# A change to a kernel

A Trainium2 kernel in Tile. Each change is traced through the code before it is run; then its result is given, and at the end why.

## The inputs

From the reference program:

~~~python
D_MODEL = 1024
BATCH = 1
SEQ = 512
DEPTH = 2
GRID_W = 64
CTX_LEN = 256
HEAD_DIM = 64
N_HEADS_A = 8
N_KV_A = 2
N_HEADS_B = 8
N_KV_B = 2
BRANCH_WIDTH = 512
CONV_K = 3
WINDOW = 128
Q_BLOCK = 128
N_BRANCH = 3
N_EXPERTS = 16
EXPERT_HIDDEN = 1024
CAPACITY_FACTOR = 2
ROPE_BASE = 10000.0
EPS = 1e-6
NEG_INF = -1e30
KV_A = N_KV_A * HEAD_DIM
KV_B = N_KV_B * HEAD_DIM
KV_END = 2 * KV_A + 2 * KV_B
OFF_QA = KV_END
OFF_QB = OFF_QA + N_HEADS_A * HEAD_DIM
OFF_CONV = OFF_QB + N_HEADS_B * HEAD_DIM
OFF_GATE = OFF_CONV + 3 * BRANCH_WIDTH
PROJ_WIDTH = OFF_GATE + N_BRANCH * D_MODEL
DEPTH_2 = 1
A_HEAD_DIM = 64
A_HEADS_PER_GROUP = 4
A_GROUPS = ((128, 1), (512, 4), (2048, 16))
A_HEADS = A_HEADS_PER_GROUP * len(A_GROUPS)
A_WIDTH = A_HEADS * A_HEAD_DIM
A_OUT = A_HEADS_PER_GROUP * A_HEAD_DIM
A_ROT_DIM = A_HEAD_DIM // 4
A_ROPE_THETA = 500000.0
B_HEADS = 8
B_NOPE = 64
B_ROPE = 32
B_QK = B_NOPE + B_ROPE
B_V = 64
B_Q_RANK = 512
B_KV_RANK = 256
B_ROPE_THETA = 10000.0
def setup_inputs(seed=0):
    out = dict(first_inputs(seed))
    for name, value in second_inputs(seed + 1).items():
        if name != "x":
            out[name + "_2"] = value
    return out
def setup_inputs(seed=0):
    import zlib
    import numpy as np
    out = dict(_drawn_inputs(seed))
    spreads = {}
    factors = {'g_mix': 3.532,
     'g_ffn': 4.627,
     'qg_a': 8.0,
     'kg_a': 8.0,
     'qg_b': 8.0,
     'kg_b': 8.0,
     'sink_b': 8.0,
     'b_gate_2': 64.0,
     'mla_q_norm_2': 22.68,
     'norm_mix_pre_2': 6.072,
     'mla_kv_norm_2': 8.0,
     'w_o_a_2': 3.127,
     'norm_mix_post_2': 8.0,
     'norm_mlp_pre_2': 8.0,
     'norm_mlp_post_2': 21.702}
    for name, (base, spread) in spreads.items():
        noise = np.random.default_rng([zlib.crc32(name.encode()), seed]).standard_normal(out[name].shape)
        drawn = base * np.exp(spread * noise) if base else spread * noise
        out[name] = __import__('jax').numpy.asarray(drawn.astype(out[name].dtype))
    for name, factor in factors.items():
        out[name] = (out[name] * factor).astype(out[name].dtype)
    return out
~~~

## The kernel

This version passes the check below. Parts that the changes do not touch are left out, as marked.

~~~python
import itertools
from contextlib import ExitStack
import numpy as np
import concourse.bass as bass
import concourse.tile as tile
from concourse import mybir
F32 = mybir.dt.float32
F32R = mybir.dt.float32r
BF16 = mybir.dt.bfloat16
U32 = mybir.dt.uint32
AF = mybir.ActivationFunctionType
ALU = mybir.AluOpType
AX = mybir.AxisListType.X
PSUM = bass.MemoryType.PSUM
DRAM = bass.MemoryType.DRAM
D = 1024
KD = 8
TL = 512
TC = 256
NE = 16
EPS = 1e-6
MASKED = -(2.0 ** 100)
def shape_constants():
# ... lines 24 to 41 left out
    row, col = (n // 64).astype(f), (n % 64).astype(f)
# ... lines 43 to 53 left out
    lat = (r // 64) == (e % 2)
# ... lines 55 to 60 left out
class Kernel:
# ... lines 62 to 67 left out
    def mm3(self, ps, wh, wl, xh, xl, first, last, skip=False):
        mm = self.nc.tensor.matmul
        mm(ps, wh, xh, start=first, stop=False, skip_group_check=skip)
        mm(ps, wh, xl, start=False, stop=False, skip_group_check=skip)
        mm(ps, wl, xh, start=False, stop=last, skip_group_check=skip)
# ... lines 73 to 118 left out
        ps = [self.pd.tile([128, 512], F32, name="d", tag="d") for _ in range(min(n, self.nd))]
        return ps + [self.po.tile([128, 512], F32, name="o", tag="o") for _ in range(n - len(ps))]
    def tm(self, W, nk, c0, ncol, xh, xl, T, consume, arriving=False, pairs=False):
        nt = T // 128
        per = 1024 // ncol
        chunks = [(ch, min(per, nk - ch)) for ch in range(0, nk, per)]
        def product(t, ps, ch, ck, h, l, only=None):
# ... lines 126 to 210 left out
    def spread(self, r, T, tag="oj"):
        nc = self.nc
        ps = self.pt.tile([128, 512], F32, name="rps", tag="t")
        for t in range(T // 128):
            dg = self.sp.tile([128, 128], F32, name="diag", tag="diag", bufs=2)
# ... lines 216 to 222 left out
    def norm(self, x, nk, T, n):
        nc = self.nc
        acc = None
# ... lines 226 to 232 left out
        nt = T // 128
        ps = self.pt.tile([128, 512], F32, name="nps", tag="t")
# ... lines 235 to 242 left out
    def norm_split(self, x, nk, T, A, B, h, l, r=None, rows=None):
# ... lines 244 to 267 left out
        acc = None
# ... lines 269 to 275 left out
        ps = self.pt.tile([128, 512], F32, name="nps", tag="t")
# ... lines 277 to 280 left out
        ps = self.pt.tile([128, 512], F32, name="nps", tag="t")
        self.fold(ps, acc, slice(0, 4))
        self.rstd(r, ps[:, :4], D)
    def fold(self, ps, acc, columns=slice(0, 8)):
# ... lines 285 to 291 left out
        ps = self.pd.tile([128, 512], F32, name="cps", tag="d")
# ... lines 293 to 296 left out
    def constants(self):
        nc, A, cp = self.nc, self.A, self.cp
        self.ident = cp.tile([128, 128], F32, name="ident")
# ... lines 300 to 306 left out
        self.ones = cp.tile([128, 128], F32, name="ones")
# ... lines 308 to 429 left out
    def mcol(self, l, i, p):
        return self.mod[l][:, i, p * 8:p * 8 + 8]
    def load_transposed(self, src, T, dst, tok):
        nc = self.nc
        nt = T // 128
# ... lines 435 to 438 left out
        for t in range(nt):
            xt = tok[:, t]
            for hf in range(2):
# ... lines 442 to 446 left out
                pv = ps.rearrange("p (j f) -> p j f", j=4)
# ... lines 448 to 477 left out
        nc, tp = self.nc, self.tp
        shape = lambda a: a[:, :H * 128].rearrange("p (t h d) -> p t h d", t=2, d=64)
        sq, n = (shape(tp.tile([128, 512], F32, name=nm, tag="hn", bufs=4)) for nm in ("hsq", "hn"))
# ... lines 481 to 497 left out
    def kv_consume(self, gain, kT, V):
        nc = self.nc
        def consume(t, ps):
            raw = self.tp.tile([128, 512], F32, name="kvraw", tag="hn", bufs=4)
            nc.scalar.activation(raw, ps, AF.Copy)
            rv = raw.rearrange("p (t h d) -> p t h d", t=2, d=64)
            n = self.head_norm(rv[:, :, 0:2], 2, gain, t)
            khl = self.tp.tile([128, 4, 2, 2, 64], F32R, name="khl", tag="big", bufs=2)
            nb = n[:, :, None, :].to_broadcast([128, 4, 2, 64])
            nc.scalar.activation(khl[:, :, 0], nb, AF.Copy)
            nc.vector.tensor_sub(khl[:, :, 1], nb, khl[:, :, 0])
            for g in range(2):
                v = V[g][:, t:t + 2].rearrange("p t (a d) -> p t a d", d=64)
                nc.scalar.activation(v[:, :, g], rv[:, :, 2 + g], AF.Copy)
                nc.vector.tensor_sub(v[:, :, 1 - g], rv[:, :, 2 + g], v[:, :, g])
# ... lines 513 to 525 left out
    def q_consume(self, gain, qT):
        nc = self.nc
        def consume(t, ps):
            raw = self.tp.tile([128, 512], F32, name="qraw", tag="hn", bufs=4)
            nc.scalar.activation(raw, ps, AF.Copy)
            n = self.head_norm(raw.rearrange("p (t h d) -> p t h d", t=2, d=64), 4, gain, t)
            qhl = self.tp.tile([128, 8, 2, 64], F32R, name="qhl", tag="big", bufs=2)
# ... lines 533 to 544 left out
    def softmax_head(self, S, s0, s1, sink):
        nc = self.nc
        st = self.sp.tile([128, 4], F32, name="st", tag="st")
        nm, ls, es = st[:, 0:1], st[:, 1:2], st[:, 2:3]
        nc.vector.tensor_reduce(nm, S[:, s0:s1], axis=AX, op=ALU.max, negate=True)
# ... lines 550 to 557 left out
        nc.vector.tensor_scalar(p, p, ls, None, ALU.mult)
        return p
    def pv(self, probs, c, o, v, first, last):
        nc = self.nc
        pt = self.pt.tile([128, 512], F32, name="ppt", tag="t")
        for h in range(4):
            nc.tensor.transpose(pt[:, h * 128:h * 128 + 128], probs[h], self.ident)
# ... lines 565 to 568 left out
        def products():
            nc.tensor.matmul(o, v, ph, start=first, stop=False)
            nc.tensor.matmul(o, v, pl, start=False, stop=last)
        return products
    def join(self, o, g, oh, ol, os_):
        nc = self.nc
        m, c = slice(64 * g, 64 * g + 64), slice(64 - 64 * g, 128 - 64 * g)
# ... lines 576 to 581 left out
    def attend(self, i, g, qT, kT, V, ckT, cV, lat, sink, oh, ol):
# ... lines 583 to 587 left out
        qs = slice(i * 128, i * 128 + 128)
        probs = []
        for h in range(4):
# ... lines 591 to 596 left out
            if nl:
                ks = slice(tiles[0] * 128, tiles[0] * 128 + nl)
# ... lines 599 to 601 left out
                for n, (j, m) in enumerate(ms):
# ... lines 603 to 612 left out
        for c, v in enumerate(chunks):
            products = self.pv([p[:, c * 128:c * 128 + 128] for p in probs], c, o, v, c == 0, c == len(chunks) - 1)
# ... lines 615 to 621 left out
    def conv(self, l, xh, xl, T, oh, ol):
# ... lines 623 to 626 left out
        for hf in range(2):
# ... lines 628 to 631 left out
            def xin(j, ps):
                f = hf * 2 + j
# ... lines 634 to 638 left out
                nc.vector.tensor_scalar(a, u[:, 0:T], cw[:, f:f + 1], None, ALU.mult)
                nc.vector.scalar_tensor_tensor(a, u[:, 1:T + 1], cw[:, 4 + f:5 + f], a, ALU.mult, ALU.add)
                nc.vector.scalar_tensor_tensor(a, u[:, 2:T + 2], cw[:, 8 + f:9 + f], a, ALU.mult, ALU.add)
            def bgate(j, ps):
                f = hf * 2 + j
# ... lines 644 to 646 left out
            yield from self.fm(W, 8, off + 512 + hf * 256, 256, xh, xl, T, cgate)
            yield from self.fm(W, 8, off + 1024 + hf * 256, 256, xh, xl, T, xin)
            yield from self.fm(W, 8, off + hf * 256, 256, xh, xl, T, bgate)
    def branch(self, l, b, xh, xl, T, o, md, g0=0, g1=1024):
        nc = self.nc
        W, Wb = self.A["w_in"][l], self.A["w_branch"][l][b]
        for g in range(g0, g1, 256):
            keep = {}
            def gate(j, ps):
                keep[j] = self.tp.tile([128, T], F32, name="gt", tag="tmp", bufs=5)
                nc.scalar.activation(keep[j], ps, AF.Tanh, scale=0.5)
            def mix(j, ps):
                f = g // 128 + j
                m = keep[j]
                nc.vector.scalar_tensor_tensor(m, m, 1.0, ps, ALU.add, ALU.mult)
# ... lines 662 to 668 left out
    def last_gate(self, l, b, xh, xl, T, gd):
        def gate(j, ps):
            t = self.tp.tile([128, T], F32, name="gt", tag="tmp", bufs=5)
            self.nc.scalar.activation(t, ps, AF.Tanh, scale=0.5)
            self.nc.sync.dma_start(gd[:, j, :], t)
        return self.fm(self.A["w_in"][l], 8, 3072 + b * 1024, 1024, xh, xl, T, gate)
    def last_branch(self, l, b, T, o, gd, md, mh, ml):
        nc = self.nc
        def mix(j, ps):
# ... lines 678 to 681 left out
            nc.vector.scalar_tensor_tensor(m, m, 1.0, ps, ALU.add, ALU.mult)
# ... lines 683 to 685 left out
    def mixer(self, l, lat, x2, x_dram, md, gd, kvc, sink, xpool, h2d, row0, xL=None, others=None):
        nc = self.nc
        T = TL if lat else TC
        nt = T // 128
# ... lines 690 to 694 left out
        def kv_proj(y):
# ... lines 696 to 698 left out
            kT = [self.ap.tile([128, 2, T], F32R, name="kT", tag="kT", bufs=3) for _ in range(2)]
            V = [self.ap.tile([128, nt, 128], F32R, name="V", tag="V", bufs=3) for _ in range(2)]
# ... lines 701 to 711 left out
        def units(y, g, o):
            self.flush()
            qT, (kT, V) = kv["q", g], kv[y]
            tiles = [self.attend(t, g, qT, kT[g], V[g], kvc[y][0][g], kvc[y][1][g], lat, sink if y else None,
                                 o[:, 0], o[:, 1]) for t in range(nt)]
# ... lines 717 to 734 left out
        def attention():
            yield lambda: "front" in done
            for g in range(2):
                yield lambda: ("qa", g) in done
                yield from units(0, g, kv["a"])
                done.add(("a", g))
# ... lines 741 to 745 left out
        def dense():
# ... lines 747 to 750 left out
            if others is None:
                yield from q_proj(0, 0, gain)
                done.add(("qa", 0))
                yield from q_proj(0, 1, gain)
                done.add(("qa", 1))
                yield from ahead(2)
                done.add("front")
            else:
# ... lines 759 to 761 left out
                done.add(("qa", 0))
# ... lines 763 to 768 left out
                done.add("front")
# ... lines 770 to 772 left out
                done.add(("qa", 1))
# ... lines 774 to 784 left out
            done.add(("q", 0))
            yield from c(512, 1024)
            done.add("c")
            yield lambda: ("a", 1) in done
            yield from q_proj(1, 1, gain_b)
            done.add(("q", 1))
# ... lines 791 to 800 left out
        gt = self.sp.tile([128, 8], F32, name="gt1", tag="gt1")
        nc.vector.tensor_scalar(gt, self.mcol(l, i, 2), 0.5, None, ALU.mult)
        put, finish = self.ffn_input(l, lat, T, xn, h2d, row0)
        def residual(j, ps):
            xo = self.tp.tile([128, T], F32, name="xo", tag="tmp", bufs=5)
            nc.sync.dma_start(xo, x_dram[:, j, :])
            nc.vector.scalar_tensor_tensor(xn[:, j, :], ps, gt[:, j:j + 1], xo, ALU.mult, ALU.add)
            put(j)
        self.do(self.fm(self.A["w_out"][l], 8, 0, 1024, mh, ml, T, residual))
        finish()
        return xn
    def ffn_input(self, l, lat, T, x, h2d, row0):
        nc = self.nc
        i = 0 if lat else 1
        nt = T // 128
        A, B = self.mcol(l, i, 4), self.mcol(l, i, 3)
        u = self.op.tile([128, 8, T], F32, name="u", tag="o")
        w3 = self.tp.tile([128, 3, 8, NE], F32, name="wr", tag="hn", bufs=4)
        wr, wb = w3[:, 0], w3[:, 1:]
# ... lines 820 to 827 stand in the diff
                nc.vector.tensor_scalar(dg, self.ident, B[:, hf * 4 + j:hf * 4 + j + 1], None, ALU.mult)
                nc.tensor.matmul(pb[:, j * 128:j * 128 + 128], self.ones, dg, start=True, stop=True)
            nc.scalar.activation(row[hf], pb, AF.Copy)
        pb = self.pt.tile([128, 512], F32, name="bps", tag="t")
        nc.tensor.matmul(pb[:, :NE], self.ones, wb[:, 1, 0], start=True, stop=True)
        nc.vector.tensor_copy(wb[:, 1, 1], pb[:, :NE])
        acc = self.tp.tile([128, 512], F32, name="acc", tag="oj", bufs=1)[:, :T]
        lg = self.po.tile([128, 512], F32, name="o", tag="o")[:, :nt * NE].rearrange("p (t e) -> p t e", e=NE)
        def put(j):
            sq = acc if j == 0 else self.tp.tile([128, 512], F32, name="sq", tag="tmp", bufs=5)[:, :T]
            nc.scalar.activation(sq, x[:, j, :], AF.Square)
            if j:
                nc.vector.tensor_add(acc, acc, sq)
            nc.scalar.activation(u[:, j, :], x[:, j, :], AF.Copy, scale=A[:, j:j + 1])
# ... lines 842 to 847 stand in the diff
            else:
                ps = self.ps.tile([128, 512], F32, name="S", tag="Sc", bufs=2)
            for t in range(nt):
                nc.tensor.matmul(ps[:, t:t + 1], acc[:, t * 128:t * 128 + 128], self.ones[:, 0:1], start=True, stop=True)
            r = self.sp.tile([128, 4], F32, name="nrc", tag="nrc", bufs=2)
# ... lines 853 to 858 stand in the diff
            nc.vector.tensor_reduce(mx[:, 0], aff, axis=AX, op=ALU.max)
            nc.vector.tensor_sub(aff, aff, mx[:, 0, :, None].to_broadcast([128, nt, NE]))
            nc.scalar.activation(aff, aff, AF.Exp)
            nc.vector.tensor_reduce(mx[:, 1], aff, axis=AX, op=ALU.add)
            nc.vector.reciprocal(mx[:, 1], mx[:, 1])
            nc.vector.tensor_mul(aff, aff, mx[:, 1, :, None].to_broadcast([128, nt, NE]))
            self.aff[i] = halves
# ... lines 866 to 871 stand in the diff
                    ps = self.pt.tile([128, 512], F32, name="hpt", tag="t")
                    for j in range(4):
# ... lines 874 to 889 stand in the diff
        nc = self.nc
        T = TL if lat else TC
        i = 0 if lat else 1
        cap = 2 * T // NE
        rep = 128 // cap
        aff = self.aff[i]
        H = T // 2
        if pool is None:
            lg = [self.tp.tile([2 * NE, T], F32, name="lg", tag="tmp", bufs=5)[:, :H] for j in range(3)]
            small = self.tp.tile([2 * NE, 2 * cap + 256], F32, name="topk", tag="hn", bufs=4)
            turn = self.sp.tile([128, 128], F32, name="turn", tag="diag", bufs=2)
        else:
            lg = [pool.tile([2 * NE, T], F32, name=f"lg{j}")[:, :H] for j in range(3)]
            small = pool.tile([2 * NE, 512], F32, name="topk")[:, :2 * cap + 256]
            turn = pool.tile([128, 128], F32, name="turn")
        nc.sync.dma_start(turn, self.A["k_turn"][i])
        pt = self.pd.tile([128, 512], F32, name="apt", tag="d")
        for t in range(H // 128):
            nc.tensor.transpose(pt[:2 * NE, t * 128:t * 128 + 128], aff[:, t].rearrange("p h e -> p (h e)"), self.ident)
        nc.vector.tensor_copy(lg[0], pt[:2 * NE, :H])
        yield
        val, idx = small[:, :cap], small[:, cap:2 * cap].bitcast(U32)
        cur = lg[0]
        for j in range(cap // 8):
            js = slice(j * 8, j * 8 + 8)
            nc.vector.max(val[:, js], cur)
            nc.vector.max_index(idx[:, js], val[:, js], cur)
# ... lines 917 to 922 left out
        nc.vector.tensor_copy(both[:, 0], idx[:, None, :].to_broadcast([2 * NE, rep, cap]))
        nc.vector.tensor_copy(both[:, 1], val[:, None, :].to_broadcast([2 * NE, rep, cap]))
        pt = self.pd.tile([128, 512], F32, name="rpt", tag="d")
        for j in range(2):
            nc.tensor.transpose(pt[:, j * 2 * NE:(j + 1) * 2 * NE], both[:, j].rearrange("e r c -> e (r c)"),
                                self.ident[:2 * NE, :2 * NE])
        ab = self.sp.tile([128, 2, 2, NE], F32, name="ab", tag="ab", bufs=1)
        nc.vector.tensor_copy(ab, pt[:, :4 * NE].rearrange("p (j h e) -> p j h e", j=2, h=2))
        rv = pt[:, 4 * NE:6 * NE].rearrange("p (j e) -> p j e", j=2)
        nc.tensor.matmul(rv, turn, ab[:, :, 1], start=True, stop=True)
        a, b = ab[:, :, 0], ab[:, :, 1]
        route = self.cp.tile([128, 2, NE], F32, name=f"route{i}", tag=f"route{i}")
        nc.vector.tensor_tensor(b[:, 1], a[:, 1], rv[:, 1], ALU.is_ge)
        nc.vector.tensor_tensor(route[:, 1], a[:, 1], rv[:, 1], ALU.max)
        nc.vector.tensor_scalar(b[:, 0], rv[:, 0], float(H), None, ALU.add)
# ... lines 938 to 941 left out
    def slots(self, lat, ctx):
# ... lines 943 to 950 left out
        if ctx is not None:
            nc.vector.tensor_mul(t[:, 1], rm[:, 1], ctx[:, 0])
            cidx = cp.tile([128, NE // 4], F32, name="cidx", tag="cidx")
            nc.vector.tensor_reduce(cidx, t[:, 1].rearrange("p (i j) -> p i j", j=4), axis=AX, op=ALU.add)
            nc.vector.scalar_tensor_tensor(t[:, 1], rm[:, 1], float(TL), t[:, 1], ALU.mult, ALU.add)
            nc.vector.tensor_add(t[:, 0], t[:, 0], t[:, 1])
        gidx = cp.tile([128, NE], U32, name="gidx", tag="gidx")
        nc.vector.tensor_copy(gidx, t[:, 0])
        return gidx, pidx, cidx
    def experts(self, l, xL, xCd, h2d):
        nc, A = self.nc, self.A
        with ExitStack() as es:
            P = lambda n, b, **k: self.pool(es, n, b, **k)
            rp, wp, xp, yp, kp = P("er", 5), P("ew", 3), P("ex", 2), P("ey", 2), P("ek", 1)
            pa, pu, py, pm = (P(n, 1, space=PSUM) for n in ("pa", "pu", "py", "pm"))
            lat, ctx = self.route[0], self.route[1]
            gidx, pidx, cidx = self.slots(lat, ctx)
            iota = kp.tile([128, TL], F32, name="iota")
            nc.scalar.dma_start(iota, A["k_iota"])
            xC = kp.tile([128, 8, TC], F32, name="xCe")
            def product(ps, x, W):
                xh, xl = x
                for c in range(4):
# ... lines 974 to 979 left out
                    for i in range(2):
                        k = c * 2 + i
                        for f in range(2):
                            fs = slice(f * 512, f * 512 + 512)
                            self.mm3(ps[:, fs], xh[:, k, :], xl[:, k, :], h[:, i, fs], lo[:, i, fs], k == 0, k == 7)
                    yield
            def turned(src, nm):
                th = xp.tile([128, 8, 128], F32R, name=nm + "h", tag=nm + "h")
                tl = xp.tile([128, 8, 128], F32R, name=nm + "l", tag=nm + "l")
                src = src if not callable(src) else src()
                for hf in range(2):
                    pt = pm.tile([128, 4, 128], F32, name="ept", tag="d", bufs=2)
                    for j in range(4):
                        k = hf * 4 + j
                        nc.tensor.transpose(pt[:, j], src[:, k * 128:k * 128 + 128], self.ident)
                    ks = slice(hf * 4, hf * 4 + 4)
# ... lines 996 to 998 left out
            def gather(e):
                xs = xp.tile([128, 1024], F32, name="xs", tag="xs")
                nc.gpsimd.indirect_dma_start(out=xs, out_offset=None, in_=h2d,
                                             in_offset=bass.IndirectOffsetOnAxis(ap=gidx[:, e:e + 1], axis=0))
                return xs
            yl = {}
            def put(nm, e, ps, rows, gates, bufs):
# ... lines 1006 to 1010 left out
                nc.scalar.activation(yh[rows], ps[rows], AF.Copy, scale=gt)
                nc.vector.scalar_tensor_tensor(y2[rows], ps[rows], gt, yh[rows].bitcast(F32), ALU.mult, ALU.subtract)
            def one_hot(T, idx, nm):
                hot = xp.tile([128, T], F32R, name=nm, tag=nm, bufs=2 if nm == "hot" else 1)
                nc.vector.tensor_scalar(hot, iota[:, :T], idx, None, ALU.is_equal)
                return hot
            def scatter(parts, T, x, gt2, last):
                acc = xp.tile([128, 1024], F32, name="xs", tag="xs") if last else None
                for f in range(8):
                    fs = slice(f * 128, f * 128 + 128)
                    if last and T == TL and f in (2, 4):
                        wide = (pa, pu)[f // 4].tile([128, 1024], F32, name="scw", tag="au"[f // 4])
                    if last and T == TL and 2 <= f < 6:
                        pt = wide[:, f % 2 * 512:f % 2 * 512 + 512]
                    else:
                        pt = pm.tile([128, 512], F32, name="scp", tag="d", bufs=2)
# ... lines 1027 to 1031 left out
                    nc.vector.scalar_tensor_tensor(x[:, f, :], pt[:, :T], gt2[:, f:f + 1], x[:, f, :], ALU.mult, ALU.add)
                    if last:
                        a = acc[:, f % 2 * T:f % 2 * T + T]
                        sq = xp.tile([128, 1024], F32, name="sa", tag="sa")[:, :T] if f > 1 else a
# ... lines 1036 to 1039 left out
                if last:
                    r = self.r[T] = self.cp.tile([128, 8], F32, name=f"r{T}", tag=f"r{T}")
                    ps = pm.tile([128, 512], F32, name="nps", tag="d", bufs=2)
                    cs = slice(0, T // 128)
                    self.fold(ps, [acc[:, i * T:i * T + T] for i in range(2)], cs)
                    self.rstd(r[:, cs], ps[:, cs], D)
                    yield
            def finish(e, ps):
                q = e // 4
                put(f"yp{e // 2 % 2}", e, ps, slice(64 * (e % 2), 64 * (e % 2) + 64), lat, 2)
                r = (2, 0, 3, 1)[e % 4]
                put("yc", e, ps, slice(32 * r, 32 * r + 32), ctx, 1)
                if e % 4 == 3:
                    parts = [(yl.pop((f"yp{i}", 0)), yl.pop((f"yp{i}", 1)),
                              one_hot(TL, pidx[:, 2 * q + i:2 * q + i + 1], "hot")) for i in range(2)]
                    self.background.append(scatter(parts, TL, xL, self.mcol(l, 0, 5), q == 3))
                    part = (yl.pop(("yc", 0)), yl.pop(("yc", 1)), one_hot(TC, cidx[:, q:q + 1], "hotc"))
                    self.background.append(scatter([part], TC, xC, self.mcol(l, 1, 5), q == 3))
            def run(g, n=4):
                for _ in range(n):
# ... lines 1060 to 1066 left out
            for e in range(-1, NE):
# ... lines 1068 to 1077 left out
                if more:
                    s = xp.tile([128, 1024], F32, name="sa", tag="sa")
# ... lines 1080 to 1094 left out
    def last_experts(self, l, xL, h2d):
        nc, A = self.nc, self.A
        with ExitStack() as es:
            P = lambda n, b, **k: self.pool(es, n, b, **k)
            raws = [(P("era", 8, side="right"), 8), (P("erb", 10, side="right"), 10)]
            raws = itertools.cycle([p for p, n in raws for _ in range(n)])
            kp, yp, xp = P("ek", 1), P("ey", 2), P("ex", 2)
            pa, pu, py, pm = (P(n, 1, space=PSUM) for n in ("pa", "pu", "py", "pm"))
            lat = self.route[0]
            gidx = kp.tile([128, NE // 2], U32, name="gpair")
            nc.vector.tensor_copy(gidx, self.slots(lat, None)[1])
            iota = kp.tile([128, TL], F32, name="iota")
            nc.scalar.dma_start(iota, A["k_iota"])
            halves = (slice(0, 64), slice(64, 128))
            stretch = lambda a: a.rearrange("r (c p i) -> r c i p", c=2, i=2)
            ordered = lambda a: a.rearrange("r (c i p) -> r c i p", c=2, i=2)
            def product(ps, x, W):
                for c in range(4):
                    raw = next(raws).tile([128, 2, 1024], F32, name="eraw")
                    nc.sync.dma_start(raw, W[c * 256:c * 256 + 256, :].rearrange("(p i) f -> p i f", i=2))
                    for i in range(2):
                        k = c * 2 + i
                        for j in range(2):
# ... lines 1118 to 1134 stand in the diff
                for m in range(4):
                    nc.tensor.transpose(pt[:, m], s[:, m * 128:m * 128 + 128], self.ident)
                a = xp.tile([128, 4, 128], F32, name="at", tag="at")
# ... lines 1138 to 1144 stand in the diff
                        nc.tensor.matmul(pts[m], ys[f0 // 4][:, m * 128:m * 128 + 128], hot, start=True, stop=True)
                    for m in range(4):
                        f = f0 + m
                        nc.vector.scalar_tensor_tensor(xL[:, f, :], pts[m], gt2[:, f:f + 1], xL[:, f, :], ALU.mult, ALU.add)
                        if last:
                            a = acc[:, f % 2 * TL:f % 2 * TL + TL]
                            sq = xp.tile([128, TL], F32, name="sq", tag="s") if f > 1 else a
                            nc.scalar.activation(sq, xL[:, f, :], AF.Square)
                            if f > 1:
                                (nc.gpsimd if f % 2 == 0 else nc.vector).tensor_add(a, a, sq)
                    yield
                if last:
                    r = self.r[TL] = self.cp.tile([128, 8], F32, name=f"r{TL}", tag=f"r{TL}")
                    ps = pm.tile([128, 512], F32, name="nps", tag="d", bufs=5)
                    cs = slice(4, 8)
                    self.fold(ps, [acc[:, i * TL:i * TL + TL] for i in range(2)], cs)
                    self.rstd(r[:, cs], ps[:, cs], D)
                    yield
            def finish(e, ps):
                ys = []
                for j, m in enumerate(halves):
                    y = yp.tile([128, 512], F32R, name="y", tag=f"y{j}")
                    gt = lat[m, 1, e:e + 1]
                    nc.scalar.activation(y[m], ps[m], AF.Copy, scale=gt)
                    nc.vector.scalar_tensor_tensor(y[halves[1 - j]], ps[m], gt, y[m].bitcast(F32), ALU.mult, ALU.subtract)
                    ys.append(y)
                hot = xp.tile([128, TL], F32R, name="hot", tag="hot")
                nc.vector.tensor_scalar(hot, iota, lat[:, 0, e:e + 1], None, ALU.is_equal)
                self.background.append(scatter(ys, hot, self.mcol(l, 0, 5), e == NE - 1))
            def run(g, n=4):
                for _ in range(n):
# ... lines 1176 to 1178 left out
            xs = pair(0)
            pga = acc(pa, "pga")
            run(product(pga, xs[0], A["w_e_gate"][l, 0]))
            s = None
            for e in range(-1, NE):
                more = e + 1 < NE
                if e >= 0 and more:
                    pga = acc(pa, "pga")
                    g = product(pga, xs[e + 1], A["w_e_gate"][l, e + 1])
# ... lines 1188 to 1192 left out
                if more:
                    s = xp.tile([128, 512], F32, name="s", tag="s")
                    nc.scalar.activation(ordered(s), stretch(pga), AF.Silu)
                if e + 2 < NE and e % 2 == 0:
                    xs += pair(e // 2 + 1)
# ... lines 1198 to 1201 left out
                if more:
                    pup = acc(pu, "pup")
                    run(product(pup, xs[e + 1], A["w_e_up"][l, e + 1]))
                    nc.vector.tensor_mul(ordered(s), ordered(s), stretch(pup))
# ... lines 1206 to 1210 left out
    def open_dense(self, es, d=3, t=2, nraw=2, nw=3, **k):
# ... lines 1212 to 1214 left out
        self.tp, self.sp = self.pool(es, "tmp", 2), self.pool(es, "small", 4)
        if not k:
            self.wps = [(self.pool(es, "w", 3), nraw, nw)]
        self.pt, self.ps = self.pool(es, "pt", t, space=PSUM), self.pool(es, "ps", 1, space=PSUM)
        self.pd, self.po = self.pool(es, "pd", d, space=PSUM), self.pool(es, "po", 1, space=PSUM)
    def attention_pools(self, es, **k):
        self.ap, self.pp, self.hp = self.pool(es, "at", **k), self.pool(es, "pp", 2, **k), self.pool(es, "hp", 2, **k)
    def first_block(self):
        nc, A = self.nc, self.A
        dp = self.dp
        xLd = dp.tile([128, 8, TL], F32, name="xLd")
        xCd = dp.tile([128, 8, TC], F32, name="xCd")
        mLd = dp.tile([128, 8, TL], F32, name="mLd")
        mCd = dp.tile([128, 8, TC], F32, name="mCd")
        gLd = dp.tile([128, 8, TL], F32, name="gLd")
# ... lines 1230 to 1235 stand in the diff
        xL = None
        for l in range(2):
            first = l == 0
            with ExitStack() as es:
                if first:
                    kvp = self.pool(es, "ckv")
                with ExitStack() as e1:
                    self.open_dense(e1)
                    self.hx, self.op = self.pool(e1, "hx"), self.pool(e1, "o")
                    if not first:
                        kvp = self.pool(e1, "ckv")
                    self.attention_pools(e1, side="right")
                    if first:
# ... lines 1249 to 1251 left out
                    if first:
# ... lines 1253 to 1256 left out
                        nc.vector.tensor_scalar(sinks[:, 1], sinks[:, 0], -1.0, None, ALU.mult)
# ... lines 1258 to 1263 left out
                    def arrive():
                        xc = self.ap.tile([128, 8, TC], F32, name="xC", tag="qT", bufs=2)
                        def lat(rows):
                            self.norm_split(xL, 8, TL, self.mcol(l, 0, 1), self.mcol(l, 0, 0), hl[0], hl[1], r, rows)
                        if first:
                            tok = [self.hx.tile([128, 4, D], F32, name="tok", tag="x" + c) for c in "hl"]
                            ada = self.first_ada(self.op.tile([128, 4, 1024], F32, name="wada", tag="o"))
                            for _ in self.load_transposed(A["x"][0], TL, xL, tok[0]):
                                pass
                            ctx = self.load_transposed(A["ctx"][0], TC, xc, tok[1])
# ... lines 1274 to 1277 left out
                            for _ in ctx:
# ... lines 1279 to 1282 left out
                        if first:
# ... lines 1284 to 1297 left out
                        for c in (range(4), range(4, 8)):
                            self.norm_split(xc, 8, TC, self.mcol(l, 1, 1), self.mcol(l, 1, 0), h[:, 0], h[:, 1], r, c)
                            yield
                        if first:
# ... lines 1302 to 1306 left out
                    if first:
# ... lines 1308 to 1311 left out
                    xL = self.mixer(l, True, hl, xLd, mLd, gLd, kvc, sink, self.xlp, h2d, 0, xL, arrive())
                if first:
                    with ExitStack() as e1:
# ... lines 1315 to 1330 left out
                        xC = self.mixer(0, False, [hh, hl], xCd, mCd, gCd, kvc, sink, xcp, h2d, TL)
                        self.drain()
                        nc.gpsimd.dma_start(xCd, xC)
            if first:
                self.experts(l, xL, xCd, h2d)
            else:
                self.last_experts(l, xL, h2d)
# ... lines 1338 to 1345 left out
    def small_rotary(self, x, tab, t, half):
        nc = self.nc
        H = x.shape[1]
        w = self.sp.tile([128, 2, 128], F32, name="rot", tag="rot", bufs=2)
        w = w[:, :, :H * 2 * half].rearrange("p i (h d) -> p i h d", h=H)
        a, b = w[:, 0], w[:, 1]
        cos = tab[:, t, 0, None, :].to_broadcast([128, H, half])
        sin = tab[:, t, 1, None, :].to_broadcast([128, H, half])
# ... lines 1354 to 1374 left out
    def dilated_heads(self, jp, hh, hl, pool, r, r8, parts):
# ... lines 1376 to 1382 left out
        def rotated(t, ps, scale):
            raw = self.tp.tile([128, 384], F32, name="draw", tag="hn", bufs=4)
            nc.scalar.activation(raw, ps, AF.Copy, scale=scale[:, t:t + 1])
# ... lines 1386 to 1388 left out
        def q(t, ps):
            v = rotated(t, ps, r8)
            hl_ = self.pp.tile([128, 6, 2, 64], F32R, name="dq", tag="big", bufs=2)
# ... lines 1392 to 1395 left out
        def k(t, ps):
            v = rotated(t, ps, r)
            for c in range(0, 6, 2):
                hl_ = self.pp.tile([128, 4, 2, 64], F32R, name="dk", tag="big", bufs=2)
                nb = v[:, c:c + 2, None, :].to_broadcast([128, 2, 2, 64])
# ... lines 1401 to 1405 left out
        def val(t, ps):
            raw = self.tp.tile([128, 384], F32, name="vraw", tag="hn", bufs=4)
            nc.scalar.activation(raw, ps, AF.Copy, scale=r[:, t:t + 1])
# ... lines 1409 to 1411 left out
        for nm in parts:
# ... lines 1413 to 1419 left out
            for ch in range(0, 8, 2):
                h, l = self.load_w_seg(W, ch, 2, c0, 128, 3, 256)
                for t in range(4):
                    for kk in range(2):
                        ts = slice(t * 128, t * 128 + 128)
# ... lines 1425 to 1430 left out
    def pv_chunk(self, blocks, o, vs, first, last):
        nc = self.nc
        pt = self.pt.tile([128, 512], F32, name="ppt", tag="t")
        for i in range(4):
            nc.tensor.transpose(pt[:, i * 128:i * 128 + 128], blocks[i], self.ident)
# ... lines 1436 to 1440 left out
        def products():
            for i, v in enumerate(vs):
                cs = slice(i * n, i * n + n)
                nc.tensor.matmul(o[:, cs], v, ph[:, cs], start=first, stop=False, skip_group_check=True)
                nc.tensor.matmul(o[:, cs], v, pl[:, cs], start=False, stop=last, skip_group_check=True)
        return products
    def join_head(self, o, par, oh, ol):
        nc = self.nc
        m, c = slice(64 * par, 64 * par + 64), slice(64 - 64 * par, 128 - 64 * par)
# ... lines 1450 to 1455 left out
    def dilated_attend(self, par, qT, kT, V, oh, ol, ready):
        nc = self.nc
        probs = []
        for c in range(4):
            cs = slice(c * 128, c * 128 + 128)
            S = self.ps.tile([128, 1024], F32, name="S", tag="S")
            for g, c0, ks, m0, n in ((0, 0, slice(0, 512), (3 - c) * 128, 512), (1, 512, cs, 896, 128),
# ... lines 1463 to 1484 left out
    def gate2(self, a, hh, hl, rb, gd):
        nc = self.nc
        def put(j, ps):
            g = self.tp.tile([128, TL], F32, name="g2", tag="tmp", bufs=5)
            nc.vector.tensor_mul(g, ps, rb)
            nc.scalar.activation(g, g, AF.Tanh, scale=0.5, bias=self.hb[:, a * 8 + j:a * 8 + j + 1])
            nc.sync.dma_start(gd[a][:, j, :], g)
        return self.fm(self.A["w_in_2"], 8, 3104 + a * 1024, 1024, hh, hl, TL, put)
    def mla_latents(self, hh, hl, r, vec, kpe, rq, rk, ld):
        nc, W = self.nc, self.A["w_in_2"]
        for c0, n, off, rr in ((2304, 4, 24, rq), (2816, 2, 28, rk)):
            acc = self.tp.tile([128, TL], F32, name="lacc", tag="lacc", bufs=1)
            def put(j, ps):
# ... lines 1498 to 1501 left out
                h, l = (self.tp.tile([128, TL], F32R, name="lt", tag="tmp", bufs=5) for _ in range(2))
                g = vec[:, off + j:off + j + 1]
                nc.scalar.activation(h, ps, AF.Copy, scale=g)
                nc.vector.scalar_tensor_tensor(l, ps, g, h.bitcast(F32), ALU.mult, ALU.subtract)
# ... lines 1506 to 1509 left out
            for t in range(4):
                nc.tensor.matmul(ps[:, t:t + 1], acc[:, t * 128:t * 128 + 128], self.ones[:, 0:1], start=True, stop=True)
# ... lines 1512 to 1516 left out
        ps = self.pd.tile([128, 512], F32, name="d", tag="d")
# ... lines 1518 to 1522 left out
        pt = self.pt.tile([128, 512], F32, name="kpt", tag="t")
        for t in range(4):
            nc.tensor.transpose(pt[:, t * 32:t * 32 + 32], kr[:32, t * 128:t * 128 + 128], self.ident[:32, :32])
        kf = self.tp.tile([128, 4, 32], F32, name="kf", tag="tmp", bufs=5)
        nc.vector.tensor_mul(kf, pt[:, :128].rearrange("p (t d) -> p t d", d=32), r[:, :, None].to_broadcast([128, 4, 32]))
# ... lines 1528 to 1531 left out
    def mla_heads(self, n, qn, kn, kpe, rq, rk, pool, heads):
# ... lines 1533 to 1543 left out
        def q(t, ps):
            raw = self.tp.tile([128, 384], F32, name="mraw", tag="hn", bufs=4)[:, :192]
            nc.scalar.activation(raw, ps, AF.Copy, scale=rq[:, t:t + 1])
# ... lines 1547 to 1549 left out
        def kv(t, ps):
            x = pool.tile([128, 2, 2, 96], F32R, name="mhl", tag="mhl", bufs=4)
            nc.gpsimd.tensor_copy(x[:, :, :, 64:], kpe[:, :, t, None, :].to_broadcast([128, 2, 2, 32]))
            pv, rt = ps.rearrange("p (h d) -> p h d", h=2), rk[:, t:t + 1]
# ... lines 1554 to 1563 left out
    def mla_scores(self, h, qT, kT, V, probs):
        nc = self.nc
        scale = 96.0 ** -0.5
# ... lines 1567 to 1593 left out
    def second_block(self, x):
# ... lines 1595 to 1600 left out
        with ExitStack() as es:
# ... lines 1602 to 1608 left out
            with ExitStack() as e1:
                op = self.pool(e1, "o2")
                hx, kp = self.pool(e1, "hx", side="right"), self.pool(e1, "rope2")
# ... lines 1612 to 1618 left out
                r8, rq, rk = (rr[:, i] for i in range(3))
# ... lines 1620 to 1649 left out
                with ExitStack() as e2:
# ... lines 1651 to 1653 left out
                    qn = [hx.tile([128, 8, TL], F32R, name="lat", tag=t)[:, :4] for t in ("xh", "xl")]
# ... lines 1655 to 1658 left out
                    def attend():
                        pv = iter(())
                        for h in range(9):
# ... lines 1662 to 1670 left out
                            if h < 8:
                                pv = self.mla_values(h % 2, heads[n][2], probs, oB[:, 0, n], oB[:, 1, n])
# ... lines 1673 to 1697 left out
                acc = self.tp.tile([128, TL], F32, name="acc", tag="lacc", bufs=1)
# ... lines 1699 to 1710 left out
            with ExitStack() as e1:
# ... lines 1712 to 1725 left out
                def tokens():
                    self.column_rstd(h, r2)
                    yield
                    for t in range(4):
                        for hf in range(2):
                            pt = self.pt.tile([128, 512], F32, name="hpt", tag="t")
                            for j in range(4):
                                nc.tensor.transpose(pt[:, j * 128:j * 128 + 128], h[:, hf * 4 + j, t * 128:t * 128 + 128],
                                                    self.ident)
                            o = self.tp.tile([128, 512], F32, name="htok", tag="tmp", bufs=5)
                            nc.scalar.activation(o, pt, AF.Copy)
                            nc.sync.dma_start(hd[t * 128:t * 128 + 128, hf * 512:hf * 512 + 512], o)
                            yield
                    keep.append(self.xlp.tile([128, 4, 1024], F32, name="htok", tag="x"))
                    nc.sync.dma_start(keep[0], hd.rearrange("(t p) f -> p t f", p=128))
                    yield
                self.background, self.ticks, self.period = [tokens()], -4, 1
                acc = self.tp.tile([128, TL], F32, name="acc", tag="lacc", bufs=1)
                gff = vec[:, 46:54]
                turned = []
                for g in range(4):
# ... lines 1747 to 1753 left out
                    def add(j, ps):
# ... lines 1755 to 1821 left out
~~~

## The check

Each version is built for the chip and then run in the instruction-level simulator with its race detector on. The run must end, and the outputs must be finite and agree with the reference within bounds. A version can fail by a data race, a semaphore race, a deadlock, NaN or inf, wrong values, a read of memory that it has not written, or a refusal by the build. The simulator fills memory that was never written with NaN and refuses most reads of bytes that still belong to an earlier tile. Tile gives a tile its slot at its first write; tiles of one tag take their slots in the order in which the code first writes them, while other ready work may be reordered; a deadlock over slots is found when the kernel is built. The race detector takes semaphore waits and drains, with what follows from them, as order. Queue order serves between TensorE's matmuls and transposes, except in the row-tile case below; on another engine it does not order a compute instruction's write after an earlier compute instruction's read, whatever the distance. It also counts as data races, when nothing orders them, two engines on one PSUM bank and 32-partition quadrant, reads included; two matmuls from different row tiles of one tiling mode into one bank and quadrant; and two Pool instructions in which different Q7 cores both read or both write the same 16 partitions, the cores being counted from each operand's start partition. A wait on an engine's compute instruction covers its earlier compute instructions. Most reads of SBUF or PSUM bytes last written under another tensor's name are refused, padding included.

## Change 1, to the kernel above

~~~diff
--- before.py
+++ after.py
@@ -820,8 +820,8 @@
         nc.scalar.dma_start(wr, self.A["w_router"][l].rearrange("(k p) e -> p k e", p=128))
         nc.vector.tensor_mul(wb[:, 0], wr, B[:, :, None].to_broadcast([128, 8, NE]))
         nc.vector.tensor_reduce(wb[:, 1, 0], wb[:, 0].rearrange("p k e -> p e k"), axis=AX, op=ALU.add)
-        row = [self.tp.tile([128, 512], F32, name="brow", tag="hn", bufs=4) for _ in range(2)]
-        for hf in range(2):
+        row = [self.tp.tile([128, 512], F32, name="brow", tag="hn", bufs=4) for _ in range(2)] if l == 0 else []
+        for hf in range(len(row)):
             pb = self.pt.tile([128, 512], F32, name="bps", tag="t")
             for j in range(4):
                 dg = self.sp.tile([128, 128], F32, name="diag", tag="diag", bufs=2)
@@ -842,6 +842,24 @@
             for t in range(nt):
                 nc.tensor.matmul(lg[:, t], u[:, j, t * 128:t * 128 + 128], wr[:, j, :], start=j == 0 and t == 0,
                                  stop=j == 7 and t == nt - 1, skip_group_check=True)
+            if l == 1 and j % 4 == 3:
+                tokens(j // 4)
+        def tokens(hf):
+            for t0 in range(0, nt, 2):
+                tok = self.tp.tile([128, 2, 512], F32, name="tok", tag="big", bufs=2)
+                for t in range(2):
+                    ps = self.pt.tile([128, 512], F32, name="hpt", tag="t")
+                    for j in range(4):
+                        nc.tensor.transpose(ps[:, j * 128:j * 128 + 128],
+                                            u[:, hf * 4 + j, (t0 + t) * 128:(t0 + t) * 128 + 128], self.ident)
+                    ov = tok[:, t].rearrange("t (c i p) -> t c i p", c=2, i=2)
+                    pv = ps.rearrange("t (c p i) -> t c i p", c=2, i=2)
+                    if t == 0:
+                        nc.scalar.activation(ov, pv, AF.Copy)
+                    else:
+                        nc.vector.tensor_copy(ov, pv)
+                nc.gpsimd.dma_start(self.h3d[t0 * 128:t0 * 128 + 256, hf * 512:hf * 512 + 512]
+                                    .rearrange("(t p) f -> p t f", p=128), tok)
         def finish():
             if lat:
                 ps = self.ps.tile([128, 1024], F32, name="S", tag="S")
@@ -853,6 +871,10 @@
             self.rstd(r[:, :nt], ps[:, :nt], D)
             halves = self.cp.tile([128, nt // 2, 2, NE], F32, name="aff", tag=f"aff{i}")
             aff = halves.rearrange("p t h e -> p (t h) e")
+            if l == 1:
+                r8 = self.sp.tile([128, 128], F32, name="r8", tag="diag", bufs=2)[:, :32].rearrange("p (t o) -> p t o", o=8)
+                nc.vector.tensor_copy(r8, r[:, :, None].to_broadcast([128, 4, 8]))
+                nc.gpsimd.dma_start(self.h3d[:, D:].rearrange("(t p) o -> p t o", p=128), r8)
             for t in range(nt):
                 nc.vector.scalar_tensor_tensor(halves[:, t % (nt // 2), t // (nt // 2)], lg[:, t], r[:, t:t + 1], wb[:, 1, 1], ALU.mult, ALU.add)
             mx = self.sp.tile([128, 2, nt], F32, name="mx", tag="mx", bufs=1)
@@ -866,6 +888,8 @@
             if i == 1 or l == 1:
                 for _ in self.top_k(lat):
                     pass
+            if l == 1:
+                return
             for t in range(nt):
                 tok = self.tp.tile([128, 1024], F32, name="tok", tag="big", bufs=2)
                 for hf in range(2):
@@ -874,16 +898,11 @@
                         nc.tensor.transpose(ps[:, j * 128:j * 128 + 128], u[:, hf * 4 + j, t * 128:t * 128 + 128],
                                             self.ident)
                     o = tok[:, hf * 512:hf * 512 + 512]
-                    if i == l == 0:
+                    if i == 0:
                         nc.vector.scalar_tensor_tensor(o, ps, r[:, t:t + 1], row[hf], ALU.mult, ALU.add)
-                    elif l == 0:
+                    else:
                         nc.scalar.activation(o, ps, AF.Copy, scale=r[:, t:t + 1])
                         nc.gpsimd.tensor_add(o, o, row[hf])
-                    else:
-                        ov = o.rearrange("t (c i p) -> t c i p", c=2, i=2)
-                        pv, rv = (a.rearrange("t (c p i) -> t c i p", c=2, i=2) for a in (ps, row[hf]))
-                        nc.scalar.activation(ov, pv, AF.Copy, scale=r[:, t:t + 1])
-                        nc.gpsimd.tensor_add(ov, ov, rv)
                 nc.gpsimd.dma_start(h2d[row0 + t * 128:row0 + t * 128 + 128, :], tok)
         return put, finish
     def top_k(self, lat, pool=None):
@@ -1118,17 +1137,32 @@
                             nc.tensor.matmul(ps[halves[j], :], x(k), raw[:, i, j * 512:j * 512 + 512], start=k == 0,
                                              stop=k == 7, skip_group_check=True)
                     yield
+            first = kp.tile([128, 2], U32, name="gfirst")
+            nc.vector.tensor_copy(first, lat[:, 0, 0:2])
+            B = self.mcol(l, 0, 3)
+            row = kp.tile([128, 1024], F32, name="brow")
+            for hf in range(2):
+                pb = pm.tile([128, 512], F32, name="bps", tag="d", bufs=5)
+                for j in range(4):
+                    dg = xp.tile([128, 128], F32, name="diag", tag="diag")
+                    nc.vector.tensor_scalar(dg, self.ident, B[:, hf * 4 + j:hf * 4 + j + 1], None, ALU.mult)
+                    nc.tensor.matmul(pb[:, j * 128:j * 128 + 128], self.ones, dg, start=True, stop=True)
+                nc.scalar.activation(ordered(row[:, hf * 512:hf * 512 + 512]), stretch(pb), AF.Copy)
             def pair(n):
-                xs = xp.tile([128, 1024], F32, name="xs", tag="xs")
-                nc.gpsimd.indirect_dma_start(out=xs, out_offset=None, in_=h2d,
-                                             in_offset=bass.IndirectOffsetOnAxis(ap=gidx[:, n:n + 1], axis=0))
+                xs = xp.tile([128, D + 8], F32, name="xs", tag="xs", bufs=1)
                 x = xp.tile([128, 8, 128], F32, name="xt", tag="xt")
-                for hf in range(2):
-                    pt = pm.tile([128, 4, 128], F32, name="ept", tag="d", bufs=5)
-                    for j in range(4):
-                        k = hf * 4 + j
-                        nc.tensor.transpose(pt[:, j], xs[:, k * 128:k * 128 + 128], self.ident)
-                    nc.scalar.activation(x[:, hf * 4:hf * 4 + 4], pt, AF.Copy)
+                for i, h in enumerate(halves if n == 0 else (slice(0, 128),)):
+                    idx = first[:64, i:i + 1] if n == 0 else gidx[:, n:n + 1]
+                    nc.gpsimd.indirect_dma_start(out=xs[h], out_offset=None, in_=self.h3d,
+                                                 in_offset=bass.IndirectOffsetOnAxis(ap=idx, axis=0))
+                for h in halves if n == 0 else (slice(0, 128),):
+                    nc.vector.scalar_tensor_tensor(xs[h, :D], xs[h, :D], xs[h, D:D + 1], row[h], ALU.mult, ALU.add)
+                    for hf in range(2):
+                        pt = pm.tile([128, 4, 128], F32, name="ept", tag="d", bufs=5)
+                        for j in range(4):
+                            k = hf * 4 + j
+                            nc.tensor.transpose(pt[:, j, h], xs[h, k * 128:k * 128 + 128], self.ident[h, h])
+                        nc.scalar.activation(x[:, hf * 4:hf * 4 + 4, h], pt[:, :, h], AF.Copy)
                 return [lambda k, h=h: x[:, k, h] for h in halves]
             def turned(s):
                 pt = pm.tile([128, 4, 128], F32, name="apt", tag="d", bufs=5)
@@ -1138,7 +1172,7 @@
                 nc.scalar.activation(a, pt, AF.Copy)
                 return lambda k: a[:, k % 4, halves[k // 4]]
             def scatter(ys, hot, gt2, last):
-                acc = xp.tile([128, 1024], F32, name="xs", tag="xs") if last else None
+                acc = xp.tile([128, D + 8], F32, name="xs", tag="xs", bufs=1) if last else None
                 for f0 in (0, 4):
                     pts = [pm.tile([128, 512], F32, name="scp", tag="d", bufs=5) for _ in range(4)]
                     for m in range(4):
@@ -1230,6 +1264,7 @@
         gCd = dp.tile([128, 8, TC], F32, name="gCd")
         hCd = [dp.tile([128, 8, TC], F32, name=f"hCd{i}") for i in range(2)]
         h2d = dp.tile([TL + TC, D], F32, name="h2d")
+        self.h3d = dp.tile([TL, D + 8], F32, name="h3d")
         self.vec, self.mod = {}, {}
         for l in range(2):
             self.mod[l] = self.cp.tile([128, 2, 48], F32, name=f"mod{l}")
~~~

### Trace

1. The diff, in order.
 - Hunk 1: `row` (tag "hn") and its "bps"/"diag" loop exist only for l == 0.
 - Hunk 2: `put` calls `tokens(j // 4)` at j = 3 and 7 when l == 1. `tokens` uses tag "big" (bufs 2), PSUM tag "t", reads `u`, and writes `self.h3d` columns 0..1023.
 - Hunk 3: r8 (tag "diag") is broadcast from `r` and sent to h3d columns 1024..1031.
 - Hunks 4 and 5: `finish` returns after top_k for l == 1, and the l == 1 arm of the token loop goes.
 - Hunk 6: `last_experts` builds `first` and `row`; `pair` gathers from h3d, applies scale and bias, and transposes. Expert pair 0 goes by 64-row halves. Tag "xs" has bufs=1, width 1032.
 - Hunk 7: the scatter `acc` takes that same tag shape.
 - Hunk 8: `h3d` is a DRAM tile [512, 1032].

2. Empty `row`: for l == 1 `range(len(row))` is empty. The remaining readers of `row[hf]` stand after `if l == 1: return`. The following `pb` is allocated afresh before its matmul, so no name is missing. In the loop `i == 0` means the former `i == l == 0`, because l is 0 there.

3. Which shapes reach the l == 1 path? The printed first_block calls the context mixer only under `if first`, so l == 1 means lat, T = 512, nt = 4, i = 0. `to_broadcast([128, 4, 8])` therefore agrees with `r` [128, 4].

4. `tokens(0)` by hand: t0 = 0 gives tok [128, 2, 512]; t = 0 and 1 each take an "hpt" bank, four transposes of `u[:, 0..3, ...]`, then a copy on ScalarE or VectorE. The DMA writes rows 0..255, columns 0..511. t0 = 2 writes rows 256..511. `tokens(1)` reads u[:, 4..7], last written at j = 7 just before the call, and writes columns 512..1023. With the r8 columns all 512 × 1032 elements are written, so the gather meets no NaN.

5. Can tag "t" or "big" lock? Each PSUM tile is written and emptied before the next one of its tag, and each tok is released by its own DMA. The open accumulator `lg` sits in the po pool in another bank, so a transpose's clearing of bits in a "t" bank leaves it alone. `tok` is 4096 bytes, the size of the other "big" tiles.

6. r8: the slot is a [128, 128] "diag" tile. VectorE writes its first 32 columns and the DMA reads only those 32. The source view [128, 4, 8] matches `(t p) o -> p t o` of h3d[:, 1024:]. Partition stepping happens only in dim 0 on the SBUF side.

7. Arithmetic. Formerly the row was ps·r + row, both permuted from (c p i) to (c i p). Now tok holds ps permuted the same way, `xs[h, D:D+1]` is r of the gathered token, and `row` is `ordered(...)` written from `stretch(pb)`, the same permutation within each 512 columns. `scalar_tensor_tensor(..., mult, add)` gives u·r + row. B comes from `mcol(l, 0, 3)`, which is what `ffn_input` used for i = 0. `self.ones` times diag(B) puts B[f] on every partition, so row[64:128] is right as well.

8. Operands of that instruction: both tensor inputs and the pointer scalar are in SBUF and begin at partition 0 or 64 together, so they share a start quadrant. The Trainium skill's page on VectorE lets two SBUF inputs hang the chip with a later instruction only when they start in different quadrants. The output equals in0 exactly, and column D is outside the written range.

9. Indices of pair 0. For lat, cap = 64 and rep = 128 // 64 = 2, so `lat[:, 0, e]` repeats expert e's 64 tokens in both halves; `finish` relies on this by reading `lat[m, 1, e]` for either half. `first[:64, 0]` holds expert 0's tokens and `first[:64, 1]` expert 1's. They land in xs[0:64] and xs[64:128], and the returned list gives experts 0 and 1 those halves. Is the index at partitions 0..63 a problem for an output at 64..127? The index is a list of 64 entries for 64 rows, and nothing printed ties their partitions; the Trainium skill does not say. This remains a small risk. The second half of `gidx` comes from unprinted lines of `slots` and is not altered.

10. Half transposes. For h = 64:128, `xs[h, ...]` is [64, 128] and `self.ident[h, h]` is the 64 × 64 identity beginning at the same partition, so the tile's row position matches both operands. Output is pt[:, j, 64:128], 128 partitions × 64 columns. Would row tiles 0 and 64 share a bank? The Trainium skill's PSUM page calls simultaneous writes from different row tiles into one bank and quadrant a collision. Here `pt = pm.tile(...)` is inside the loops over h and hf, so pair 0 uses four tiles over five slots.

11. Slots: pb0 and pb1 take two, then the four pt tiles take three free ones and pb0's. That reuse waits for the ScalarE read of pb0, itself after pb0's matmuls. Any later reuse of a pt slot likewise follows its `activation`, which reads all four transposes. No two row tiles meet unordered. The reads `pt[:, :, h]` cover precisely the written columns, and the four copies fill x completely.

12. xs with one slot: pair 0's tile is released by its transposes. pair(1) at e = 0 up to pair(7) at e = 12 follow, each with only earlier readers. The last scatter's `acc` is created after e = 15's finish, behind pair 7. Its columns 0..511 and 512..1023 are written at f = 0 and 1 before the adds and `fold`. There is no cycle, and the extra 8 columns are never read.

13. Ordering in DRAM: `in_=self.h3d` names the whole tile, so the gather depends on the four tok DMAs and the r8 DMA. Those waits stand in for the ones that went with the h2d writes; the printed l == 1 path has no reader of h2d left.

14. Space in `last_experts`: row 4096, diag 2 × 512 = 1024 and `first` 32 are added; xs goes from 2 × 4096 to 4128, saving 4064. Net growth is 1088 bytes. The printed tiles sum to 147456 for the raws, 6208 in kp, 8192 in yp, 25632 in xp and 16384 for xL, or 203872, against about 212992. The constants pool is largely left out, so the total cannot be formed; about 9,000 bytes remain for it. `dp` lies in DRAM.

15. Weighing: no certain fault is found. The riskiest new access is the 64-row transpose at partition 64, closed by the fresh `pt = pm.tile(...)` per half and hf. Behind it come the index at other partitions than its rows and the SBUF remainder of step 14. A pass is the forecast.

Verdict before the run: it passes the check (chance of passing: 82 in 100).

### Result

The version passed the check. It also gave the right result on a Trainium2 chip.

## Why change 1 passed

A near version produced NaN or inf:

~~~text
NonfiniteError: h3d_72 has 448 nan elements, 0.6782945736434108% of the runs that the gather moves
~~~

From that version to this one:

~~~diff
--- before.py
+++ after.py
@@ -873,5 +873,7 @@
             aff = halves.rearrange("p t h e -> p (t h) e")
             if l == 1:
-                nc.gpsimd.dma_start(self.h3d[:, D:D + 1].rearrange("(t p) o -> p t o", p=128), r[:, :nt, None])
+                r8 = self.sp.tile([128, 128], F32, name="r8", tag="diag", bufs=2)[:, :32].rearrange("p (t o) -> p t o", o=8)
+                nc.vector.tensor_copy(r8, r[:, :, None].to_broadcast([128, 4, 8]))
+                nc.gpsimd.dma_start(self.h3d[:, D:].rearrange("(t p) o -> p t o", p=128), r8)
             for t in range(nt):
                 nc.vector.scalar_tensor_tensor(halves[:, t % (nt // 2), t // (nt // 2)], lg[:, t], r[:, t:t + 1], wb[:, 1, 1], ALU.mult, ALU.add)
~~~

The easiest place to break was the tail of each `h3d` row. The tile is `dp.tile([TL, D + 8], ...)`, and `pair` gathers whole rows into `xs`, although the arithmetic reads only `xs[h, D:D + 1]` beyond column D - 1. The simulator fills memory that was never written with NaN, and it checks everything the gather moves, not only what is used later.

The near version wrote only `self.h3d[:, D:D + 1]`, one of the eight tail columns. Its message fits exactly: one 64-row gather of pair 0 moves 64 × 1032 = 66048 elements, and 64 × 7 = 448 of them are NaN, which is 0.678 %.

This version broadcasts `r` into `r8` with `to_broadcast([128, 4, 8])` and sends it to `self.h3d[:, D:]`, so all eight columns are written. The four `tok` DMAs cover rows 0..511 and columns 0..1023. Every gathered element therefore has a writer.

The rule comes from the check's statement about unwritten memory together with the message. The seven spare columns feed no printed arithmetic, so the near version's effect on a chip would likely be nil; that is not run.

The trace in hindsight. Step 4 decided it: it counts "all 512 × 1032 elements are written, so the gather meets no NaN", which is the fault the near version showed. Step 6 checks the `r8` write itself. Step 15 ranked the 64-row transpose as riskiest and did not list the row tail there.

The pass settles the doubt of step 9 about `first[:64, i:i + 1]` feeding rows 64..127, in the simulator and on the chip, and the open SBUF remainder of step 14: recounted, growth is 4096 + 1024 + 32 - 4064 = 1088 bytes and the build accepted it. The content of `gidx` in step 9 and the constants pool in step 14 rested on left-out lines.

To carry over. When a DRAM row is widened to carry an extra value to an indirect gather, check that every column of the width the gather moves is written, including spare columns that no later instruction reads.
